# A change to a kernel

A Trainium2 kernel in Tile. Each change is traced through the code before it is run; then its result is given, and at the end why.

## The inputs

From the reference program:

~~~python
D_MODEL = 1024
BATCH = 1
SEQ = 2048
DEPTH = 1
HG_HEADS = 4
HG_KDIM = 128
HG_VDIM = 128
HG_WIDTH = HG_HEADS * HG_KDIM
CHUNK = 32
LRU_WIDTH = 512
LRU_BLOCKS = 8
LRU_BLOCK_DIM = LRU_WIDTH // LRU_BLOCKS
CONV_WIDTH = 4
LRU_C = 8.0
D_MIX = HG_WIDTH + LRU_WIDTH
D_IN = 4 * HG_WIDTH + 2 * LRU_WIDTH
D_FF = -(-8 * D_MODEL // (3 * 256)) * 256
EPS = 1e-6
kernel_name = 'hybrid_hgrn2_rglru_parallel_heads'
_drawn_inputs = setup_inputs
def setup_inputs(seed: int = 0) -> dict:
    key = jax.random.key(seed)
    ks = jax.random.split(key, 20)
    f32 = jnp.float32
    nrm = lambda k, shape, scale: (jax.random.normal(k, shape, f32) * scale)
    s_lru = jax.random.uniform(ks[12], (DEPTH, LRU_WIDTH), f32, 0.9, 0.999) ** (1.0 / LRU_C)
    return {
        'x': nrm(ks[0], (BATCH, SEQ, D_MODEL), 1.0),
        'mix_norm_w': 1.0 + nrm(ks[1], (DEPTH, D_MODEL), 0.02),
        'w_in': nrm(ks[2], (DEPTH, D_MODEL, D_IN), D_MODEL ** -0.5),
        'hg_lb': nrm(ks[3], (DEPTH + 1, HG_WIDTH), 0.5),
        'hg_norm_w': 1.0 + nrm(ks[4], (DEPTH, HG_VDIM), 0.02),
        'conv_w': nrm(ks[5], (DEPTH, CONV_WIDTH, LRU_WIDTH), CONV_WIDTH ** -0.5),
        'conv_b': nrm(ks[6], (DEPTH, LRU_WIDTH), 0.02),
        'lru_wa': nrm(ks[7], (DEPTH, LRU_BLOCKS, LRU_BLOCK_DIM, LRU_BLOCK_DIM), LRU_BLOCK_DIM ** -0.5),
        'lru_ba': nrm(ks[8], (DEPTH, LRU_WIDTH), 0.02),
        'lru_wx': nrm(ks[9], (DEPTH, LRU_BLOCKS, LRU_BLOCK_DIM, LRU_BLOCK_DIM), LRU_BLOCK_DIM ** -0.5),
        'lru_bx': nrm(ks[10], (DEPTH, LRU_WIDTH), 0.02),
        'lru_a': jnp.log(s_lru) - jnp.log1p(-s_lru),
        'w_out': nrm(ks[11], (DEPTH, D_MIX, D_MODEL), D_MIX ** -0.5),
        'ffn_norm_w': 1.0 + nrm(ks[13], (DEPTH, D_MODEL), 0.02),
        'w_gate_up': nrm(ks[14], (DEPTH, D_MODEL, 2 * D_FF), D_MODEL ** -0.5),
        'w_down': nrm(ks[15], (DEPTH, D_FF, D_MODEL), D_FF ** -0.5),
        'final_norm_w': 1.0 + nrm(ks[16], (D_MODEL,), 0.02),
    }
def setup_inputs(seed=0):
    import zlib
    import numpy as np
    out = dict(_drawn_inputs(seed))
    spreads = {}
    factors = {'mix_norm_w': 3.557,
     'hg_norm_w': 6.789,
     'lru_ba': 29.469,
     'lru_bx': 26.912,
     'ffn_norm_w': 11.897,
     'final_norm_w': 8.159,
     'conv_b': 3.298}
    for name, (base, spread) in spreads.items():
        noise = np.random.default_rng([zlib.crc32(name.encode()), seed]).standard_normal(out[name].shape)
        drawn = base * np.exp(spread * noise) if base else spread * noise
        out[name] = __import__('jax').numpy.asarray(drawn.astype(out[name].dtype))
    for name, factor in factors.items():
        out[name] = (out[name] * factor).astype(out[name].dtype)
    return out
~~~

## The kernel

This version passes the check below.

~~~python
from contextlib import ExitStack
import concourse.bass as bass
import concourse.tile as tile
from concourse import mybir
from concourse._compat import with_exitstack
from concourse.masks import make_identity
F32 = mybir.dt.float32
F32R = mybir.dt.float32r
AF = mybir.ActivationFunctionType
ALU = mybir.AluOpType
P = 128
SEQ = 2048
D = 1024
KT = D // P
HEADS = 4
NU = 4
DFF = 2816
NF = DFF // P
EPS = 1e-6
T = 1024
CW = 512
NC = T // CW
TPC = CW // P
NTT = T // P
SUB = 32
FG = 2
C_LB0, C_LB1, C_CONVW, C_CONVB, C_BA, C_BX, C_A = 0, 4, 8, 24, 28, 32, 36
N_COLS = 40
@with_exitstack
def hybrid_layer(ctx: ExitStack, tc: tile.TileContext, x, norm_w, cols, hg_norm_w, w_in, gate_w, w_out, w_gu, w_down, out):
    nc = tc.nc
    const = ctx.enter_context(tc.tile_pool(name="const", bufs=1))
    sb = ctx.enter_context(tc.tile_pool(name="sb", bufs=1))
    small = ctx.enter_context(tc.tile_pool(name="small", bufs=4))
    psp = ctx.enter_context(tc.tile_pool(name="ps", bufs=4, space=bass.MemoryType.PSUM))
    def f(t):
        return t.bitcast(F32)
    def page(nm, w=CW):
        return sb.tile([P, w], F32, tag="pg", name=nm, bufs=16)
    def late(nm):
        return sb.tile([P, CW], F32, tag="late", name=nm, bufs=6)
    def bank(nm):
        return psp.tile([P, CW], F32, tag="mm", name=nm)
    def aux(nm):
        return psp.tile([P, CW], F32, tag="aux", name=nm)
    ident = const.tile([P, P], F32, name="ident")
    make_identity(nc, ident)
    mask = const.tile([P, CW], F32, name="mask")
    nc.gpsimd.memset(mask, 1.0)
    nc.gpsimd.memset(mask.rearrange("p (n s) -> p n s", s=SUB)[:, :, 0:1], 0.0)
    sc_t = []
    for i in range(2):
        s = const.tile([P, TPC, P], F32, name=f"sct{i}")
        nc.gpsimd.memset(s, 0.0)
        sc_t.append(s)
    carry = const.tile([P, HEADS, P], F32, name="carry")
    nc.gpsimd.memset(carry, 0.0)
    hist = const.tile([P, NU, 3], F32, name="hist")
    nc.gpsimd.memset(hist, 0.0)
    hst = const.tile([P, NU], F32, name="hst")
    nc.gpsimd.memset(hst, 0.0)
    par = const.tile([P, N_COLS], F32, name="par")
    nc.sync.dma_start(out=par, in_=cols)
    hgw = const.tile([P, P], F32, name="hgw")
    nc.sync.dma_start(out=hgw, in_=hg_norm_w.partition_broadcast(P))
    gw = const.tile([P, 2, NU, P], F32, name="gw")
    nc.sync.dma_start(out=gw, in_=gate_w.rearrange("g u p e -> p g u e"))
    n4 = [0]
    def tiny(w=4):
        n4[0] += 1
        return const.tile([P, w], F32, name=f"tiny{n4[0]}")
    v = nc.vector
    mhalf = tiny()
    nc.gpsimd.memset(mhalf, -0.5)
    l0, l1 = par[:, C_LB0 : C_LB0 + 4], par[:, C_LB1 : C_LB1 + 4]
    lmax, le0, le1, lsum, lb, omlb, nomlb = (tiny() for _ in range(7))
    v.tensor_tensor(out=lmax, in0=l0, in1=l1, op=ALU.max)
    v.tensor_tensor(out=le0, in0=l0, in1=lmax, op=ALU.subtract)
    v.tensor_tensor(out=le1, in0=l1, in1=lmax, op=ALU.subtract)
    nc.scalar.activation(out=le0, in_=le0, func=AF.Exp)
    nc.scalar.activation(out=le1, in_=le1, func=AF.Exp)
    v.tensor_tensor(out=lsum, in0=le0, in1=le1, op=ALU.add)
    v.reciprocal(out=lsum, in_=lsum)
    v.tensor_tensor(out=lb, in0=le0, in1=lsum, op=ALU.mult)
    v.tensor_scalar(out=omlb, in0=lb, scalar1=-1.0, scalar2=1.0, op0=ALU.mult, op1=ALU.add)
    v.tensor_scalar(out=nomlb, in0=omlb, scalar1=-1.0, scalar2=None, op0=ALU.mult)
    za = par[:, C_A : C_A + 4]
    zabs, ze, zs, zs2, zp, zr, msp, nmsp = (tiny() for _ in range(8))
    v.tensor_scalar(out=zr, in0=za, scalar1=-1.0, scalar2=None, op0=ALU.mult)
    v.tensor_tensor(out=zabs, in0=za, in1=zr, op=ALU.max)
    nc.scalar.activation(out=ze, in_=zabs, func=AF.Exp, scale=-1.0)
    v.tensor_scalar(out=zr, in0=ze, scalar1=2.0, scalar2=None, op0=ALU.add)
    v.reciprocal(out=zr, in_=zr)
    v.tensor_tensor(out=zs, in0=ze, in1=zr, op=ALU.mult)
    v.tensor_tensor(out=zs2, in0=zs, in1=zs, op=ALU.mult)
    v.tensor_scalar(out=zp, in0=zs2, scalar1=1.0 / 15.0, scalar2=None, op0=ALU.mult)
    for c in (13.0, 11.0, 9.0, 7.0, 5.0, 3.0):
        v.scalar_tensor_tensor(out=zp, in0=zp, scalar=1.0 / c, in1=zs2, op0=ALU.add, op1=ALU.mult)
    v.scalar_tensor_tensor(out=zp, in0=zp, scalar=1.0, in1=zs, op0=ALU.add, op1=ALU.mult)
    v.tensor_scalar(out=zr, in0=za, scalar1=-1.0, scalar2=0.0, op0=ALU.mult, op1=ALU.max)
    v.scalar_tensor_tensor(out=zr, in0=zp, scalar=2.0, in1=zr, op0=ALU.mult, op1=ALU.add)
    v.tensor_scalar(out=msp, in0=zr, scalar1=8.0, scalar2=None, op0=ALU.mult)
    v.tensor_scalar(out=nmsp, in0=zr, scalar1=-8.0, scalar2=None, op0=ALU.mult)
    class Stream:
        def __init__(self, specs, depth):
            self.specs, self.depth, self.made, self.next = specs, depth, {}, 0
        def emit(self, i):
            src, nm = self.specs[i]
            raw = sb.tile([P, D], F32, tag="raw", name="raw_" + nm, bufs=2)
            nc.sync.dma_start(out=raw, in_=src)
            hi = sb.tile([P, D], F32R, tag="whi", name="whi_" + nm, bufs=5)
            lo = sb.tile([P, D], F32R, tag="wlo", name="wlo_" + nm, bufs=5)
            nc.scalar.copy(out=hi, in_=raw)
            v.tensor_tensor(out=lo, in0=raw, in1=f(hi), op=ALU.subtract)
            self.made[i] = (hi, lo)
        def take(self, n=1):
            res = []
            for i in range(self.next, self.next + n):
                if i not in self.made:
                    self.emit(i)
                res.append(self.made.pop(i))
            self.next += n
            return res
        def ahead(self, n):
            for i in range(self.next, min(self.next + n, len(self.specs))):
                if i not in self.made:
                    self.emit(i)
    specs = []
    for half in range(2):
        for s in range(24):
            specs.append((w_in[s], f"in{half}_{s}"))
        for c in range(NC):
            for s in range(8):
                specs.append((w_out[s], f"o{half}_{c}_{s}"))
        fs = 0
        pend = None
        for g0 in range(0, NF, FG):
            g = list(range(g0, min(g0 + FG, NF)))
            for j, ft in enumerate(g):
                specs.append((w_gu[ft], f"g{half}_{ft}"))
                specs.append((w_gu[NF + ft], f"u{half}_{ft}"))
                if j == 0 and pend:
                    specs += [(w_down[p], f"d{half}_{p}") for p in pend]
            pend = g
        specs += [(w_down[p], f"d{half}_{p}") for p in pend]
    ws = Stream(specs, 3)
    def wvec(i, nm):
        t = sb.tile([P, D], F32, tag="wb", name=nm, bufs=1)
        nc.sync.dma_start(out=t, in_=norm_w[i].partition_broadcast(P))
        return t
    def rstd_of(parts, nm):
        ss = small.tile([P, 2], F32, tag="ss", name="ss_" + nm)
        for i, p in enumerate(parts):
            junk = late("jk_%s_%d" % (nm, i))
            nc.scalar.activation(out=junk, in_=p, func=AF.Square, scale=1.0 / 32.0, accum_out=ss[:, i : i + 1])
        rs = small.tile([P, 1], F32, tag="rs", name="rs_" + nm)
        v.scalar_tensor_tensor(out=rs, in0=ss[:, 0:1], scalar=EPS, in1=ss[:, 1:2], op0=ALU.add, op1=ALU.add)
        nc.gpsimd.tensor_tensor(out=rs, in0=rs, in1=mhalf[:, 0:1], op=ALU.pow)
        return rs
    def split(dst, src):
        nc.scalar.copy(out=dst[0], in_=src)
        v.tensor_tensor(out=dst[1], in0=src, in1=f(dst[0]), op=ALU.subtract)
    def act_tile(nm):
        return sb.tile([P, 2, KT, CW], F32R, tag="actT", name=nm, bufs=2)
    def transpose_in(dst, tt, n, src, nm):
        ps = aux("tp_%s_%d" % (nm, n))
        for j in range(4):
            nc.tensor.transpose(out=ps[:, j * P : (j + 1) * P], in_=src[:, j * P : (j + 1) * P], identity=ident)
        split([dst[:, s, n * 4 : n * 4 + 4, tt * P : (tt + 1) * P] for s in range(2)], ps.rearrange("p (k t) -> p k t", t=P))
    def feat_mm(w, xt, nm):
        ps = bank(nm)
        whi, wlo = w
        for k in range(KT):
            hi, lo = xt[:, 0, k, :], xt[:, 1, k, :]
            ks = slice(k * P, (k + 1) * P)
            nc.tensor.matmul(ps, lhsT=whi[:, ks], rhs=hi, start=(k == 0), stop=False)
            nc.tensor.matmul(ps, lhsT=wlo[:, ks], rhs=hi, start=False, stop=False)
            nc.tensor.matmul(ps, lhsT=whi[:, ks], rhs=lo, start=False, stop=(k == KT - 1))
        return ps
    def tok_mm(w4, xt, tt, nm):
        ps = bank(nm)
        tsl = slice(tt * P, (tt + 1) * P)
        for k in range(KT):
            whi, wlo = w4[k // 2]
            ks = slice((k % 2) * CW, (k % 2 + 1) * CW)
            hi, lo = xt[:, 0, k, tsl], xt[:, 1, k, tsl]
            nc.tensor.matmul(ps, lhsT=hi, rhs=whi[:, ks], start=(k == 0), stop=False)
            nc.tensor.matmul(ps, lhsT=hi, rhs=wlo[:, ks], start=False, stop=False)
            nc.tensor.matmul(ps, lhsT=lo, rhs=whi[:, ks], start=False, stop=(k == KT - 1))
        return ps
    def hg_pre(h, psq, psf, nm):
        sq, sf, lg, b = page("sq" + nm), page("sf" + nm), page("lg" + nm), page("b" + nm)
        nc.scalar.activation(out=sq, in_=psq, func=AF.Sigmoid)
        nc.scalar.activation(out=sf, in_=psf, func=AF.Sigmoid)
        v.tensor_tensor(out=sq, in0=sq, in1=psq, op=ALU.mult)
        nc.scalar.activation(out=lg, in_=sf, func=AF.Ln, scale=omlb[:, h : h + 1], bias=lb[:, h : h + 1])
        v.tensor_scalar(out=sf, in0=sf, scalar1=nomlb[:, h : h + 1], scalar2=omlb[:, h : h + 1], op0=ALU.mult, op1=ALU.add)
        v.tensor_tensor_scan(out=b, data0=mask, data1=lg, initial=0.0, op0=ALU.mult, op1=ALU.add)
        b3 = b.rearrange("p (n s) -> p n s", s=SUB)
        eb, enb = page("eb" + nm), page("enb" + nm)
        nc.scalar.activation(out=eb, in_=b, func=AF.Exp)
        v.tensor_tensor(
            out=lg.rearrange("p (n s) -> p n s", s=SUB),
            in0=b3[:, :, SUB - 1 : SUB].broadcast_to([P, CW // SUB, SUB]),
            in1=b3,
            op=ALU.subtract,
        )
        nc.scalar.activation(out=lg, in_=lg, func=AF.Exp)
        nc.scalar.activation(out=enb, in_=b, func=AF.Exp, scale=-1.0)
        def q4(t):
            return t.rearrange("p (n j s) -> p n j s", j=4, s=SUB)
        eB = small.tile([P, 4, 4], F32, tag="eB", name="eB" + nm)
        v.tensor_copy(out=eB, in_=q4(eb)[:, :, :, SUB - 1])
        G = small.tile([P, 4, 4], F32, tag="G", name="G" + nm)
        v.tensor_copy(out=G[:, :, 2:3], in_=eB[:, :, 3:4])
        v.tensor_tensor(out=G[:, :, 1:2], in0=G[:, :, 2:3], in1=eB[:, :, 2:3], op=ALU.mult)
        v.tensor_tensor(out=G[:, :, 0:1], in0=G[:, :, 1:2], in1=eB[:, :, 1:2], op=ALU.mult)
        v.tensor_tensor(out=G[:, :, 3:4], in0=G[:, :, 0:1], in1=eB[:, :, 0:1], op=ALU.mult)
        def dec(j, n=1):
            return eB[:, :, j : j + 1].unsqueeze(3).broadcast_to([P, 4, n, SUB])
        QI, R = page("QI" + nm), page("R" + nm)
        qv, ev, qi, rv = q4(sq), q4(eb), q4(QI), q4(R)
        m = ALU.mult
        v.tensor_tensor(out=qi[:, :, 0:1], in0=qv[:, :, 0:1], in1=ev[:, :, 0:1], op=m)
        v.tensor_tensor(out=rv[:, :, 0:1], in0=qv[:, :, 1:2], in1=ev[:, :, 1:2], op=m)
        v.tensor_tensor(out=ev[:, :, 2:3], in0=qv[:, :, 2:3], in1=ev[:, :, 2:3], op=m)
        v.tensor_tensor(out=ev[:, :, 1:2], in0=qv[:, :, 3:4], in1=ev[:, :, 3:4], op=m)
        v.tensor_tensor(out=ev[:, :, 3:4], in0=ev[:, :, 1:2], in1=dec(2), op=m)
        v.tensor_tensor(out=rv[:, :, 1:3], in0=ev[:, :, 2:4], in1=dec(1, 2), op=m)
        v.tensor_tensor(out=qi[:, :, 1:4], in0=rv[:, :, 0:3], in1=dec(0, 3), op=m)
        KU = page("KU" + nm)
        kv, lv, uv = q4(sf), q4(lg), q4(KU)
        v.tensor_tensor(out=enb, in0=enb, in1=sf, op=m)
        v.tensor_tensor(out=uv[:, :, 3:4], in0=kv[:, :, 3:4], in1=lv[:, :, 3:4], op=m)
        v.tensor_tensor(out=lv[:, :, 0:3], in0=kv[:, :, 0:3], in1=lv[:, :, 0:3], op=m)
        v.tensor_tensor(
            out=uv[:, :, 0:3], in0=lv[:, :, 0:3], in1=G[:, :, 0:3].unsqueeze(3).broadcast_to([P, 4, 3, SUB]), op=m
        )
        return dict(QI=QI, R=R, W=eb, kd=enb, ks=lg, KU=KU, G=G)
    flip = [0]
    def hg_post(h, st, vt, nm):
        hs = slice(h * P, (h + 1) * P)
        QI, R, W, kd, ks, KU, G = (st[k] for k in ("QI", "R", "W", "kd", "ks", "KU", "G"))
        pk = aux("pk" + nm)
        for n in range(TPC):
            nc.tensor.transpose(out=pk[:, n * P : (n + 1) * P], in_=KU[:, n * P : (n + 1) * P], identity=ident)
        kut = late("kut" + nm)
        nc.scalar.copy(out=kut, in_=pk)
        pc = aux("pc" + nm)
        for n in range(TPC):
            o = n * P
            def sl(j, k=1):
                return slice(o + j * SUB, o + (j + k) * SUB)
            rhs_d = [QI[:, sl(0)], R[:, sl(0)], W[:, sl(2)], W[:, sl(1)]]
            rhs_o = [R[:, sl(0, 3)], W[:, sl(2, 2)], W[:, sl(1)]]
            for j in range(4):
                rows = slice(j * SUB, (j + 1) * SUB)
                nc.tensor.matmul(pc[rows, sl(j)], lhsT=kd[:, sl(j)], rhs=rhs_d[j], start=True, stop=True)
                if j < 3:
                    nc.tensor.matmul(pc[rows, sl(j + 1, 3 - j)], lhsT=ks[:, sl(j)], rhs=rhs_o[j], start=True, stop=True)
        sc = sc_t[flip[0] % 2]
        flip[0] += 1
        pc4 = pc.rearrange("p (n t) -> p n t", t=P)
        for i in range(4):
            rows, cs = slice(0, (i + 1) * SUB), slice(i * SUB, (i + 1) * SUB)
            v.tensor_copy(out=sc[rows, :, cs], in_=pc4[rows, :, cs])
        nc.gpsimd.affine_select(
            out=sc, in_=sc, pattern=[[0, TPC], [1, P]], compare_op=ALU.is_ge, fill=0.0, base=0, channel_multiplier=-1
        )
        pu = aux("pu" + nm)
        for n in range(TPC):
            nc.tensor.matmul(pu[:, n * P : (n + 1) * P], lhsT=kut[:, n * P : (n + 1) * P], rhs=vt[:, n, hs], start=True, stop=True)
        S = late("S" + nm)
        states = [carry[:, h, :]] + [S[:, n * P : (n + 1) * P] for n in range(TPC - 1)] + [carry[:, h, :]]
        po = aux("po" + nm)
        for n in range(TPC):
            ns = slice(n * P, (n + 1) * P)
            nc.tensor.matmul(po[:, ns], lhsT=QI[:, ns], rhs=states[n], start=True, stop=False)
            nc.tensor.matmul(po[:, ns], lhsT=sc[:, n, :], rhs=vt[:, n, hs], start=False, stop=True)
            v.scalar_tensor_tensor(
                out=states[n + 1], in0=states[n], scalar=G[:, n, 3:4], in1=pu[:, ns], op0=ALU.mult, op1=ALU.add
            )
        ss = small.tile([P, TPC], F32, tag="oss", name="oss" + nm)
        jk = late("ojk" + nm)
        for n in range(TPC):
            ns = slice(n * P, (n + 1) * P)
            nc.scalar.activation(out=jk[:, ns], in_=po[:, ns], func=AF.Square, scale=float(P) ** -0.5, accum_out=ss[:, n : n + 1])
        v.tensor_scalar(out=ss, in0=ss, scalar1=EPS, scalar2=None, op0=ALU.add)
        nc.gpsimd.tensor_tensor(out=ss, in0=ss, in1=mhalf, op=ALU.pow)
        v.tensor_tensor(
            out=vt[:, :, hs], in0=po.rearrange("p (n e) -> p n e", e=P), in1=ss.unsqueeze(2).broadcast_to([P, TPC, P]), op=ALU.mult
        )
        nc.gpsimd.tensor_tensor(
            out=vt[:, :, hs], in0=vt[:, :, hs], in1=hgw.unsqueeze(1).broadcast_to([P, TPC, P]), op=ALU.mult
        )
    def lru_pre(u, psx, psg, nm):
        xp = sb.tile([P, CW + 4], F32, tag="xp", name="xp" + nm, bufs=2)
        v.tensor_copy(out=xp[:, 0:3], in_=hist[:, u, :])
        nc.scalar.copy(out=xp[:, 3 : 3 + CW], in_=psx)
        nc.gpsimd.tensor_copy(out=hist[:, u, :], in_=xp[:, CW : CW + 3])
        gl = page("gl" + nm)
        nc.scalar.activation(out=gl, in_=psg, func=AF.Gelu_apprx_tanh)
        xc = page("xc" + nm)
        def cw(k):
            return par[:, C_CONVW + k * 4 + u : C_CONVW + k * 4 + u + 1]
        v.tensor_scalar(
            out=xc, in0=xp[:, 0:CW], scalar1=cw(0), scalar2=par[:, C_CONVB + u : C_CONVB + u + 1], op0=ALU.mult, op1=ALU.add
        )
        for k in range(1, 4):
            v.scalar_tensor_tensor(out=xc, in0=xp[:, k : k + CW], scalar=cw(k), in1=xc, op0=ALU.mult, op1=ALU.add)
        return gl, xc
    def lru_post(u, gl, xc, y, nm):
        pr, pi = aux("pr" + nm), aux("pi" + nm)
        nc.tensor.matmul(pr, lhsT=gw[:, 0, u, :], rhs=xc, start=True, stop=True)
        nc.tensor.matmul(pi, lhsT=gw[:, 1, u, :], rhs=xc, start=True, stop=True)
        r, ig, t = late("r" + nm), late("ig" + nm), late("t" + nm)
        us = slice(u, u + 1)
        nc.scalar.activation(out=r, in_=pr, func=AF.Sigmoid, bias=par[:, C_BA + u : C_BA + u + 1])
        nc.scalar.activation(out=ig, in_=pi, func=AF.Sigmoid, bias=par[:, C_BX + u : C_BX + u + 1])
        nc.scalar.activation(out=t, in_=r, func=AF.Tanh, scale=msp[:, us])
        nc.scalar.activation(out=r, in_=r, func=AF.Exp, scale=nmsp[:, us])
        nc.gpsimd.tensor_tensor(out=ig, in0=ig, in1=xc, op=ALU.mult)
        v.tensor_tensor(out=xc, in0=r, in1=r, op=ALU.mult)
        v.scalar_tensor_tensor(out=t, in0=xc, scalar=1.0, in1=t, op0=ALU.add, op1=ALU.mult)
        nc.scalar.activation(out=t, in_=t, func=AF.Sqrt)
        v.tensor_tensor(out=ig, in0=ig, in1=t, op=ALU.mult)
        v.tensor_tensor_scan(out=t, data0=r, data1=ig, initial=hst[:, us], op0=ALU.mult, op1=ALU.add)
        nc.gpsimd.tensor_copy(out=hst[:, us], in_=t[:, CW - 1 : CW])
        v.tensor_tensor(out=y[:, u, :], in0=t, in1=gl, op=ALU.mult)
    for half in range(2):
        t0 = half * T
        wmix = wvec(0, f"wmix{half}")
        ws.ahead(2)
        xt = []
        for c in range(NC):
            xn = act_tile(f"xn{half}_{c}")
            xt.append(xn)
            for tt in range(TPC):
                nm = f"x{half}_{c}_{tt}"
                r0 = t0 + c * CW + tt * P
                xs = []
                for n in range(2):
                    p = sb.tile([P, CW], F32, tag="xin", name=f"{nm}_{n}", bufs=4)
                    nc.sync.dma_start(out=p, in_=x[r0 : r0 + P, n * CW : (n + 1) * CW])
                    xs.append(p)
                rs = rstd_of(xs, nm)
                for n in range(2):
                    v.scalar_tensor_tensor(
                        out=xs[n], in0=xs[n], scalar=rs, in1=wmix[:, n * CW : (n + 1) * CW], op0=ALU.mult, op1=ALU.mult
                    )
                    transpose_in(xn, tt, n, xs[n], nm)
            if c == 0:
                wv = ws.take(4)
            vt = sb.tile([P, TPC, CW], F32, tag="big", name=f"v{half}_{c}", bufs=4)
            if c == 0:
                vts = []
            vts.append(vt)
            for tt in range(TPC):
                ps = tok_mm(wv, xn, tt, f"pv{half}_{c}_{tt}")
                nc.scalar.copy(out=vt[:, tt, :], in_=ps)
        ys = [sb.tile([P, NU, CW], F32, tag="big", name=f"y{half}_{c}", bufs=4) for c in range(NC)]
        pend = []
        for s in range(8):
            i = s // 2
            ws.ahead(2)
            wa, wb = ws.take(2)
            ws.ahead(2)
            for c in range(NC):
                nm = f"{half}_{s}_{c}"
                pa = feat_mm(wa, xt[c], "pa" + nm)
                pb = feat_mm(wb, xt[c], "pb" + nm)
                if s % 2 == 0:
                    st = hg_pre(i, pa, pb, nm)
                    nxt = lambda i=i, st=st, c=c, nm=nm: hg_post(i, st, vts[c], nm)
                else:
                    gl, xc = lru_pre(i, pa, pb, nm)
                    nxt = lambda i=i, gl=gl, xc=xc, c=c, nm=nm: lru_post(i, gl, xc, ys[c], nm)
                pend.append(nxt)
                if len(pend) > 1:
                    pend.pop(0)()
        wg = ws.take(4)
        mixes = []
        for c in range(NC):
            sgs = []
            for tt in range(TPC):
                ps = tok_mm(wg, xt[c], tt, f"pg{half}_{c}_{tt}")
                if pend:
                    pend.pop(0)()
                sg = page(f"sg{half}_{c}_{tt}")
                nc.scalar.activation(out=sg, in_=ps, func=AF.Silu)
                v.tensor_tensor(out=vts[c][:, tt, :], in0=vts[c][:, tt, :], in1=sg, op=ALU.mult)
            mx = act_tile(f"mx{half}_{c}")
            for tt in range(TPC):
                transpose_in(mx, tt, 0, vts[c][:, tt, :], f"o{half}_{c}_{tt}")
            for u in range(NU):
                split([mx[:, s, 4 + u, :] for s in range(2)], ys[c][:, u, :])
            mixes.append(mx)
        wffn = wvec(1, f"wffn{half}")
        hp = [[None, None] for _ in range(NTT)]
        ht = []
        for c in range(NC):
            for n in range(2):
                wo = ws.take(4)
                for tt in range(TPC):
                    g = c * TPC + tt
                    nm = f"h{half}_{g}_{n}"
                    xr = sb.tile([P, CW], F32, tag="xin", name="xr" + nm, bufs=4)
                    nc.sync.dma_start(out=xr, in_=x[t0 + g * P : t0 + (g + 1) * P, n * CW : (n + 1) * CW])
                    ps = tok_mm(wo, mixes[c], tt, "po" + nm)
                    hp[g][n] = page(nm)
                    v.tensor_tensor(out=hp[g][n], in0=xr, in1=ps, op=ALU.add)
            hn = act_tile(f"hn{half}_{c}")
            ht.append(hn)
            for tt in range(TPC):
                g = c * TPC + tt
                nm = f"hs{half}_{g}"
                rs = rstd_of(hp[g], nm)
                for n in range(2):
                    p = sb.tile([P, CW], F32, tag="xin", name=f"{nm}_{n}", bufs=4)
                    v.scalar_tensor_tensor(
                        out=p, in0=hp[g][n], scalar=rs, in1=wffn[:, n * CW : (n + 1) * CW], op0=ALU.mult, op1=ALU.mult
                    )
                    transpose_in(hn, tt, n, p, nm)
        wfin = wvec(2, f"wfin{half}")
        def down(tiles, gi, last):
            wd = ws.take(len(tiles))
            for g in range(NTT):
                for n in range(2):
                    ps = bank(f"pd{half}_{gi}_{g}_{n}")
                    tsl, nsl = slice(g * P, (g + 1) * P), slice(n * CW, (n + 1) * CW)
                    for j, a in enumerate(tiles):
                        whi, wlo = wd[j]
                        nc.tensor.matmul(ps, lhsT=a[:, 0, tsl], rhs=whi[:, nsl], start=(j == 0), stop=False)
                        nc.tensor.matmul(ps, lhsT=a[:, 0, tsl], rhs=wlo[:, nsl], start=False, stop=False)
                        nc.tensor.matmul(ps, lhsT=a[:, 1, tsl], rhs=whi[:, nsl], start=False, stop=(j == len(tiles) - 1))
                    v.tensor_tensor(out=hp[g][n], in0=hp[g][n], in1=ps, op=ALU.add)
                if last:
                    rs = rstd_of(hp[g], f"f{half}_{g}")
                    r0 = t0 + g * P
                    for n in range(2):
                        nsl = slice(n * CW, (n + 1) * CW)
                        v.scalar_tensor_tensor(
                            out=hp[g][n], in0=hp[g][n], scalar=rs, in1=wfin[:, nsl], op0=ALU.mult, op1=ALU.mult
                        )
                        nc.sync.dma_start(out=out[r0 : r0 + P, nsl], in_=hp[g][n])
        prev = None
        gi = 0
        for g0 in range(0, NF, FG):
            tiles = []
            for j, ft in enumerate(range(g0, min(g0 + FG, NF))):
                wa, wb = ws.take(2)
                at = sb.tile([P, 2, T], F32R, tag="big", name=f"a{half}_{ft}", bufs=4)
                tiles.append(at)
                for c in range(NC):
                    nm = f"{half}_{ft}_{c}"
                    pa = feat_mm(wa, ht[c], "fg" + nm)
                    pb = feat_mm(wb, ht[c], "fu" + nm)
                    st = sb.tile([P, CW + 4], F32, tag="xp", name="st" + nm, bufs=2)[:, 0:CW]
                    nc.scalar.activation(out=st, in_=pa, func=AF.Silu)
                    v.tensor_tensor(out=st, in0=st, in1=pb, op=ALU.mult)
                    split([at[:, s, c * CW : (c + 1) * CW] for s in range(2)], st)
                if j == 0 and prev:
                    down(prev, gi, False)
                    gi += 1
            prev = tiles
        down(prev, gi, True)
_INS = ["x", "norm_w", "cols", "hg_norm_w", "w_in", "gate_w", "w_out", "w_gu", "w_down"]
def _layout(i):
    import numpy as np
    a = {k: np.asarray(t) for k, t in i.items()}
    W = 512
    def by_rows(w):
        n = w.shape[1] // W
        w = w.reshape(4, 2, P, n, W).transpose(3, 0, 2, 1, 4)
        return w.reshape(n * 4, P, D)
    def by_cols(w):
        n = w.shape[1] // P
        return w.reshape(KT, P, n, P).transpose(2, 1, 0, 3).reshape(n, P, D)
    w = a["w_in"][0]
    q, f_, v_, g_, lx, lg = (w[:, j * W : (j + 1) * W] for j in range(6))
    units = [by_rows(v_)]
    for j in range(4):
        s = slice(j * P, (j + 1) * P)
        units += [by_cols(t[:, s]) for t in (q, f_, lx, lg)]
    units.append(by_rows(g_))
    def col(t):
        return t.reshape(-1, 4, P).transpose(2, 0, 1).reshape(P, -1)
    cols = np.concatenate(
        [col(t) for t in (a["hg_lb"], a["conv_w"][0], a["conv_b"], a["lru_ba"], a["lru_bx"], a["lru_a"])], axis=1
    )
    gate_w = np.zeros((2, NU, P, P), np.float32)
    for m, t in enumerate((a["lru_wa"][0], a["lru_wx"][0])):
        for b in range(8):
            o = (b % 2) * 64
            gate_w[m, b // 2, o : o + 64, o : o + 64] = t[b]
    return {
        "x": a["x"][0],
        "norm_w": np.stack([a["mix_norm_w"][0], a["ffn_norm_w"][0], a["final_norm_w"]]),
        "cols": cols,
        "hg_norm_w": a["hg_norm_w"][0],
        "w_in": np.concatenate(units, axis=0),
        "gate_w": gate_w,
        "w_out": by_rows(a["w_out"][0]),
        "w_gu": by_cols(a["w_gate_up"][0]),
        "w_down": a["w_down"][0].reshape(NF, P, D),
    }
def kernel(**inputs):
    import numpy as np
    import concourse.bacc as bacc
    from concourse.bass_utils import run_bass_kernel_spmd
    laid = _layout(inputs)
    nc = bacc.Bacc("TRN2", target_bir_lowering=False, num_devices=1, dynamic_dma_scratch_size=2048)
    arrays, args = {}, []
    for name in _INS:
        t = np.ascontiguousarray(laid[name])
        arrays["in_" + name] = t
        args.append(nc.dram_tensor("in_" + name, t.shape, mybir.dt.from_np(t.dtype), kind="ExternalInput").ap())
    o = nc.dram_tensor("out_h", (SEQ, D), mybir.dt.float32, kind="ExternalOutput").ap()
    with tile.TileContext(nc) as tc:
        hybrid_layer(tc, *args, o)
    r = run_bass_kernel_spmd(nc, [arrays], core_ids=[0])
    return r.results[0]["out_h"].reshape(1, SEQ, D)
~~~

## The check

Each version is built for the chip and then run in the instruction-level simulator with its race detector on. The run must end, and the outputs must be finite and agree with the reference within bounds. A version can fail by a data race, a semaphore race, a deadlock, NaN or inf, wrong values, a read of memory that it has not written, or a refusal by the build. The simulator fills memory that was never written with NaN and refuses most reads of bytes that still belong to an earlier tile. Tile gives a tile its slot at its first write; tiles of one tag take their slots in the order in which the code first writes them, while other ready work may be reordered; a deadlock over slots is found when the kernel is built. The race detector takes semaphore waits and drains, with what follows from them, as order. Queue order serves between TensorE's matmuls and transposes, except in the row-tile case below; on another engine it does not order a compute instruction's write after an earlier compute instruction's read, whatever the distance. It also counts as data races, when nothing orders them, two engines on one PSUM bank and 32-partition quadrant, reads included; two matmuls from different row tiles of one tiling mode into one bank and quadrant; and two Pool instructions in which different Q7 cores both read or both write the same 16 partitions, the cores being counted from each operand's start partition. A wait on an engine's compute instruction covers its earlier compute instructions. Most reads of SBUF or PSUM bytes last written under another tensor's name are refused, padding included.

## Change 1, to the kernel above

~~~diff
--- before.py
+++ after.py
@@ -24,10 +24,10 @@
 NTT = T // P
 SUB = 32
 FG = 2
-C_LB0, C_LB1, C_CONVW, C_CONVB, C_BA, C_BX, C_A = 0, 4, 8, 24, 28, 32, 36
-N_COLS = 40
+C_LB0, C_LB1, C_CONVW, C_CONVB, C_BA, C_BX, C_A, C_NW = 0, 4, 8, 24, 28, 32, 36, 40
+N_COLS = 48
 @with_exitstack
-def hybrid_layer(ctx: ExitStack, tc: tile.TileContext, x, norm_w, cols, hg_norm_w, w_in, gate_w, w_out, w_gu, w_down, out):
+def hybrid_layer(ctx: ExitStack, tc: tile.TileContext, x, x_t, norm_w, cols, hg_norm_w, w_in, gate_w, w_out, w_gu, w_down, out):
     nc = tc.nc
     const = ctx.enter_context(tc.tile_pool(name="const", bufs=1))
     sb = ctx.enter_context(tc.tile_pool(name="sb", bufs=1))
@@ -35,8 +35,8 @@
     psp = ctx.enter_context(tc.tile_pool(name="ps", bufs=4, space=bass.MemoryType.PSUM))
     def f(t):
         return t.bitcast(F32)
-    def page(nm, w=CW):
-        return sb.tile([P, w], F32, tag="pg", name=nm, bufs=16)
+    def page(nm, dt=F32):
+        return sb.tile([P, CW], dt, tag="pg", name=nm, bufs=16)
     def late(nm):
         return sb.tile([P, CW], F32, tag="late", name=nm, bufs=6)
     def bank(nm):
@@ -45,7 +45,7 @@
         return psp.tile([P, CW], F32, tag="aux", name=nm)
     ident = const.tile([P, P], F32, name="ident")
     make_identity(nc, ident)
-    mask = const.tile([P, CW], F32, name="mask")
+    mask = const.tile([P, CW], mybir.dt.bfloat16, name="mask")
     nc.gpsimd.memset(mask, 1.0)
     nc.gpsimd.memset(mask.rearrange("p (n s) -> p n s", s=SUB)[:, :, 0:1], 0.0)
     sc_t = []
@@ -53,8 +53,8 @@
         s = const.tile([P, TPC, P], F32, name=f"sct{i}")
         nc.gpsimd.memset(s, 0.0)
         sc_t.append(s)
-    carry = const.tile([P, HEADS, P], F32, name="carry")
-    nc.gpsimd.memset(carry, 0.0)
+    carry = const.tile([P, 2, HEADS, P], F32, name="carry")
+    nc.gpsimd.memset(carry[:, 0], 0.0)
     hist = const.tile([P, NU, 3], F32, name="hist")
     nc.gpsimd.memset(hist, 0.0)
     hst = const.tile([P, NU], F32, name="hst")
@@ -63,12 +63,19 @@
     nc.sync.dma_start(out=par, in_=cols)
     hgw = const.tile([P, P], F32, name="hgw")
     nc.sync.dma_start(out=hgw, in_=hg_norm_w.partition_broadcast(P))
-    gw = const.tile([P, 2, NU, P], F32, name="gw")
-    nc.sync.dma_start(out=gw, in_=gate_w.rearrange("g u p e -> p g u e"))
+    ones = const.tile([P, 1], F32, name="ones")
+    nc.gpsimd.memset(ones, 1.0)
+    graw = sb.tile([P, D], F32, tag="raw", name="graw", bufs=2)
+    nc.sync.dma_start(out=graw, in_=gate_w)
+    gwh = const.tile([P, D], F32R, name="gwh")
+    gwl = const.tile([P, D], F32R, name="gwl")
+    nc.scalar.copy(out=gwh, in_=graw)
+    nc.vector.tensor_tensor(out=gwl, in0=graw, in1=f(gwh), op=ALU.subtract)
+    tinies = const.tile([P, 17, 4], F32, name="tinies")
     n4 = [0]
-    def tiny(w=4):
+    def tiny():
         n4[0] += 1
-        return const.tile([P, w], F32, name=f"tiny{n4[0]}")
+        return tinies[:, n4[0] - 1, :]
     v = nc.vector
     mhalf = tiny()
     nc.gpsimd.memset(mhalf, -0.5)
@@ -197,7 +204,7 @@
         v.tensor_scalar(out=sf, in0=sf, scalar1=nomlb[:, h : h + 1], scalar2=omlb[:, h : h + 1], op0=ALU.mult, op1=ALU.add)
         v.tensor_tensor_scan(out=b, data0=mask, data1=lg, initial=0.0, op0=ALU.mult, op1=ALU.add)
         b3 = b.rearrange("p (n s) -> p n s", s=SUB)
-        eb, enb = page("eb" + nm), page("enb" + nm)
+        eb, nx = page("eb" + nm), page("nx" + nm)
         nc.scalar.activation(out=eb, in_=b, func=AF.Exp)
         v.tensor_tensor(
             out=lg.rearrange("p (n s) -> p n s", s=SUB),
@@ -205,65 +212,65 @@
             in1=b3,
             op=ALU.subtract,
         )
+        def q5(t):
+            return t.rearrange("p (n c h s) -> p n c h s", c=2, h=2, s=SUB)
+        def ha(t):
+            return t.rearrange("p (m h s) -> p m h s", h=2, s=SUB)
+        nc.scalar.activation(out=ha(nx)[:, :, 0, :], in_=ha(lg)[:, :, 0, :], func=AF.Exp, scale=-1.0)
+        nc.scalar.activation(out=ha(nx)[:, :, 1, :], in_=ha(b)[:, :, 1, :], func=AF.Exp, scale=-1.0)
         nc.scalar.activation(out=lg, in_=lg, func=AF.Exp)
-        nc.scalar.activation(out=enb, in_=b, func=AF.Exp, scale=-1.0)
-        def q4(t):
-            return t.rearrange("p (n j s) -> p n j s", j=4, s=SUB)
-        eB = small.tile([P, 4, 4], F32, tag="eB", name="eB" + nm)
-        v.tensor_copy(out=eB, in_=q4(eb)[:, :, :, SUB - 1])
-        G = small.tile([P, 4, 4], F32, tag="G", name="G" + nm)
-        v.tensor_copy(out=G[:, :, 2:3], in_=eB[:, :, 3:4])
-        v.tensor_tensor(out=G[:, :, 1:2], in0=G[:, :, 2:3], in1=eB[:, :, 2:3], op=ALU.mult)
-        v.tensor_tensor(out=G[:, :, 0:1], in0=G[:, :, 1:2], in1=eB[:, :, 1:2], op=ALU.mult)
-        v.tensor_tensor(out=G[:, :, 3:4], in0=G[:, :, 0:1], in1=eB[:, :, 0:1], op=ALU.mult)
-        def dec(j, n=1):
-            return eB[:, :, j : j + 1].unsqueeze(3).broadcast_to([P, 4, n, SUB])
-        QI, R = page("QI" + nm), page("R" + nm)
-        qv, ev, qi, rv = q4(sq), q4(eb), q4(QI), q4(R)
+        eB = small.tile([P, TPC, 4], F32, tag="eB", name="eB" + nm)
+        v.tensor_copy(out=eB, in_=eb.rearrange("p (n j s) -> p n j s", j=4, s=SUB)[:, :, :, SUB - 1])
+        G = small.tile([P, TPC, 4], F32, tag="G", name="G" + nm)
         m = ALU.mult
-        v.tensor_tensor(out=qi[:, :, 0:1], in0=qv[:, :, 0:1], in1=ev[:, :, 0:1], op=m)
-        v.tensor_tensor(out=rv[:, :, 0:1], in0=qv[:, :, 1:2], in1=ev[:, :, 1:2], op=m)
-        v.tensor_tensor(out=ev[:, :, 2:3], in0=qv[:, :, 2:3], in1=ev[:, :, 2:3], op=m)
-        v.tensor_tensor(out=ev[:, :, 1:2], in0=qv[:, :, 3:4], in1=ev[:, :, 3:4], op=m)
-        v.tensor_tensor(out=ev[:, :, 3:4], in0=ev[:, :, 1:2], in1=dec(2), op=m)
-        v.tensor_tensor(out=rv[:, :, 1:3], in0=ev[:, :, 2:4], in1=dec(1, 2), op=m)
-        v.tensor_tensor(out=qi[:, :, 1:4], in0=rv[:, :, 0:3], in1=dec(0, 3), op=m)
-        KU = page("KU" + nm)
-        kv, lv, uv = q4(sf), q4(lg), q4(KU)
-        v.tensor_tensor(out=enb, in0=enb, in1=sf, op=m)
-        v.tensor_tensor(out=uv[:, :, 3:4], in0=kv[:, :, 3:4], in1=lv[:, :, 3:4], op=m)
-        v.tensor_tensor(out=lv[:, :, 0:3], in0=kv[:, :, 0:3], in1=lv[:, :, 0:3], op=m)
+        v.tensor_copy(out=G[:, :, 1:2], in_=eB[:, :, 3:4])
+        v.tensor_tensor(out=G[:, :, 2:3], in0=eB[:, :, 2:3], in1=eB[:, :, 3:4], op=m)
+        v.tensor_tensor(out=G[:, :, 0:1], in0=G[:, :, 2:3], in1=eB[:, :, 1:2], op=m)
+        v.tensor_tensor(out=G[:, :, 3:4], in0=G[:, :, 0:1], in1=eB[:, :, 0:1], op=m)
+        def bc(t, j, w):
+            return t[:, :, j : j + 1].broadcast_to([P, TPC, w])
+        QI, W = page("QI" + nm), page("W" + nm)
+        qv, ev, nv, iv, wv = q5(sq), q5(eb), q5(nx), q5(QI), q5(W)
+        X, Y, A, B = 0, 1, 0, 1
+        v.tensor_tensor(out=ha(QI)[:, :, A], in0=ha(sq)[:, :, A], in1=ha(eb)[:, :, A], op=m)
+        v.tensor_tensor(out=wv[:, :, X, A], in0=qv[:, :, X, A], in1=nv[:, :, X, A], op=m)
+        v.tensor_tensor(out=wv[:, :, X, B], in0=qv[:, :, X, B], in1=ev[:, :, X, B], op=m)
+        v.tensor_tensor(out=ev[:, :, Y, A], in0=qv[:, :, Y, A], in1=nv[:, :, Y, A], op=m)
+        v.tensor_tensor(out=ev[:, :, Y, B], in0=qv[:, :, Y, B], in1=ev[:, :, Y, B], op=m)
+        v.tensor_tensor(out=iv[:, :, X, B], in0=wv[:, :, X, B], in1=bc(eB, 0, SUB), op=m)
+        v.tensor_tensor(out=iv[:, :, Y, B], in0=ev[:, :, Y, B], in1=bc(eB, 2, SUB), op=m)
+        hv = QI.rearrange("p (n c s) -> p n c s", c=2, s=2 * SUB)
+        wh = W.rearrange("p (n c s) -> p n c s", c=2, s=2 * SUB)
+        v.tensor_tensor(out=wh[:, :, Y], in0=hv[:, :, Y], in1=bc(eB, 1, 2 * SUB), op=m)
+        v.tensor_tensor(out=hv[:, :, Y], in0=wh[:, :, Y], in1=bc(eB, 0, 2 * SUB), op=m)
+        v.tensor_tensor(out=ha(nx)[:, :, A], in0=ha(sf)[:, :, A], in1=ha(lg)[:, :, A], op=m)
+        v.tensor_tensor(out=ha(nx)[:, :, B], in0=ha(sf)[:, :, B], in1=ha(nx)[:, :, B], op=m)
+        v.tensor_tensor(out=ha(lg)[:, :, B], in0=ha(sf)[:, :, B], in1=ha(lg)[:, :, B], op=m)
         v.tensor_tensor(
-            out=uv[:, :, 0:3], in0=lv[:, :, 0:3], in1=G[:, :, 0:3].unsqueeze(3).broadcast_to([P, 4, 3, SUB]), op=m
+            out=q5(lg)[:, :, :, A], in0=q5(nx)[:, :, :, A], in1=G[:, :, 0:2].unsqueeze(3).broadcast_to([P, TPC, 2, SUB]), op=m
         )
-        return dict(QI=QI, R=R, W=eb, kd=enb, ks=lg, KU=KU, G=G)
+        v.tensor_tensor(out=q5(lg)[:, :, X, B], in0=q5(lg)[:, :, X, B], in1=bc(G, 2, SUB), op=m)
+        return dict(QI=QI, W=W, Wy=eb, K=nx, KU=lg, G=G)
     flip = [0]
-    def hg_post(h, st, vt, nm):
+    def hg_mid(h, c, st, vt, nm):
         hs = slice(h * P, (h + 1) * P)
-        QI, R, W, kd, ks, KU, G = (st[k] for k in ("QI", "R", "W", "kd", "ks", "KU", "G"))
+        W, Wy, K, KU, G = (st[k] for k in ("W", "Wy", "K", "KU", "G"))
         pk = aux("pk" + nm)
         for n in range(TPC):
             nc.tensor.transpose(out=pk[:, n * P : (n + 1) * P], in_=KU[:, n * P : (n + 1) * P], identity=ident)
         kut = late("kut" + nm)
         nc.scalar.copy(out=kut, in_=pk)
         pc = aux("pc" + nm)
+        H = P // 2
         for n in range(TPC):
             o = n * P
-            def sl(j, k=1):
-                return slice(o + j * SUB, o + (j + k) * SUB)
-            rhs_d = [QI[:, sl(0)], R[:, sl(0)], W[:, sl(2)], W[:, sl(1)]]
-            rhs_o = [R[:, sl(0, 3)], W[:, sl(2, 2)], W[:, sl(1)]]
-            for j in range(4):
-                rows = slice(j * SUB, (j + 1) * SUB)
-                nc.tensor.matmul(pc[rows, sl(j)], lhsT=kd[:, sl(j)], rhs=rhs_d[j], start=True, stop=True)
-                if j < 3:
-                    nc.tensor.matmul(pc[rows, sl(j + 1, 3 - j)], lhsT=ks[:, sl(j)], rhs=rhs_o[j], start=True, stop=True)
+            nc.tensor.matmul(pc[0:H, o : o + P], lhsT=K[:, o : o + H], rhs=W[:, o : o + P], start=True, stop=True)
+            nc.tensor.matmul(pc[H:P, o + H : o + P], lhsT=K[:, o + H : o + P], rhs=Wy[:, o + H : o + P], start=True, stop=True)
         sc = sc_t[flip[0] % 2]
         flip[0] += 1
         pc4 = pc.rearrange("p (n t) -> p n t", t=P)
-        for i in range(4):
-            rows, cs = slice(0, (i + 1) * SUB), slice(i * SUB, (i + 1) * SUB)
-            v.tensor_copy(out=sc[rows, :, cs], in_=pc4[rows, :, cs])
+        v.tensor_copy(out=sc[0:H, :, 0:H], in_=pc4[0:H, :, 0:H])
+        v.tensor_copy(out=sc[:, :, H:P], in_=pc4[:, :, H:P])
         nc.gpsimd.affine_select(
             out=sc, in_=sc, pattern=[[0, TPC], [1, P]], compare_op=ALU.is_ge, fill=0.0, base=0, channel_multiplier=-1
         )
@@ -271,15 +278,20 @@
         for n in range(TPC):
             nc.tensor.matmul(pu[:, n * P : (n + 1) * P], lhsT=kut[:, n * P : (n + 1) * P], rhs=vt[:, n, hs], start=True, stop=True)
         S = late("S" + nm)
-        states = [carry[:, h, :]] + [S[:, n * P : (n + 1) * P] for n in range(TPC - 1)] + [carry[:, h, :]]
+        states = [carry[:, c % 2, h, :]] + [S[:, n * P : (n + 1) * P] for n in range(TPC - 1)] + [carry[:, 1 - c % 2, h, :]]
+        for n in range(TPC):
+            v.scalar_tensor_tensor(
+                out=states[n + 1], in0=states[n], scalar=G[:, n, 3:4], in1=pu[:, n * P : (n + 1) * P], op0=ALU.mult, op1=ALU.add
+            )
+        st["S"], st["sc"] = states, sc
+    def hg_post(h, st, vt, nm):
+        hs = slice(h * P, (h + 1) * P)
+        QI, S, sc = st["QI"], st["S"], st["sc"]
         po = aux("po" + nm)
         for n in range(TPC):
             ns = slice(n * P, (n + 1) * P)
-            nc.tensor.matmul(po[:, ns], lhsT=QI[:, ns], rhs=states[n], start=True, stop=False)
+            nc.tensor.matmul(po[:, ns], lhsT=QI[:, ns], rhs=S[n], start=True, stop=False)
             nc.tensor.matmul(po[:, ns], lhsT=sc[:, n, :], rhs=vt[:, n, hs], start=False, stop=True)
-            v.scalar_tensor_tensor(
-                out=states[n + 1], in0=states[n], scalar=G[:, n, 3:4], in1=pu[:, ns], op0=ALU.mult, op1=ALU.add
-            )
         ss = small.tile([P, TPC], F32, tag="oss", name="oss" + nm)
         jk = late("ojk" + nm)
         for n in range(TPC):
@@ -308,11 +320,16 @@
         )
         for k in range(1, 4):
             v.scalar_tensor_tensor(out=xc, in0=xp[:, k : k + CW], scalar=cw(k), in1=xc, op0=ALU.mult, op1=ALU.add)
-        return gl, xc
-    def lru_post(u, gl, xc, y, nm):
+        xh, xl = page("xh" + nm, dt=F32R), page("xl" + nm, dt=F32R)
+        split((xh, xl), xc)
+        return gl, xc, xh, xl
+    def lru_post(u, gl, xc, xh, xl, y, nm):
         pr, pi = aux("pr" + nm), aux("pi" + nm)
-        nc.tensor.matmul(pr, lhsT=gw[:, 0, u, :], rhs=xc, start=True, stop=True)
-        nc.tensor.matmul(pi, lhsT=gw[:, 1, u, :], rhs=xc, start=True, stop=True)
+        for m, pg in enumerate((pr, pi)):
+            gs = slice((m * NU + u) * P, (m * NU + u + 1) * P)
+            nc.tensor.matmul(pg, lhsT=gwh[:, gs], rhs=xh, start=True, stop=False)
+            nc.tensor.matmul(pg, lhsT=gwl[:, gs], rhs=xh, start=False, stop=False)
+            nc.tensor.matmul(pg, lhsT=gwh[:, gs], rhs=xl, start=False, stop=True)
         r, ig, t = late("r" + nm), late("ig" + nm), late("t" + nm)
         us = slice(u, u + 1)
         nc.scalar.activation(out=r, in_=pr, func=AF.Sigmoid, bias=par[:, C_BA + u : C_BA + u + 1])
@@ -329,12 +346,13 @@
         v.tensor_tensor(out=y[:, u, :], in0=t, in1=gl, op=ALU.mult)
     for half in range(2):
         t0 = half * T
-        wmix = wvec(0, f"wmix{half}")
-        ws.ahead(2)
         xt = []
         for c in range(NC):
             xn = act_tile(f"xn{half}_{c}")
             xt.append(xn)
+            direct = half == 0 and c == 0
+            if not direct:
+                dg, pbc = late(f"dg{half}_{c}"), aux(f"tpb{half}_{c}")
             for tt in range(TPC):
                 nm = f"x{half}_{c}_{tt}"
                 r0 = t0 + c * CW + tt * P
@@ -343,12 +361,29 @@
                     p = sb.tile([P, CW], F32, tag="xin", name=f"{nm}_{n}", bufs=4)
                     nc.sync.dma_start(out=p, in_=x[r0 : r0 + P, n * CW : (n + 1) * CW])
                     xs.append(p)
+                if direct and tt == 0:
+                    ws.ahead(1)
+                    wmix = wvec(0, "wmix")
+                    ws.ahead(2)
                 rs = rstd_of(xs, nm)
-                for n in range(2):
+                if direct:
+                    for n in range(2):
+                        v.scalar_tensor_tensor(
+                            out=xs[n], in0=xs[n], scalar=rs, in1=wmix[:, n * CW : (n + 1) * CW], op0=ALU.mult, op1=ALU.mult
+                        )
+                        transpose_in(xn, tt, n, xs[n], nm)
+                else:
+                    ts = slice(tt * P, (tt + 1) * P)
+                    nc.gpsimd.tensor_scalar(out=dg[:, ts], in0=ident, scalar1=rs, scalar2=None, op0=ALU.mult)
+                    nc.tensor.matmul(pbc[:, ts], lhsT=ones.broadcast_to([P, P]), rhs=dg[:, ts], start=True, stop=True)
+            if not direct:
+                for k in range(KT):
+                    p = sb.tile([P, CW], F32, tag="xin", name=f"xk{half}_{c}_{k}", bufs=4)
+                    nc.sync.dma_start(out=p, in_=x_t[k * P : (k + 1) * P, t0 + c * CW : t0 + (c + 1) * CW])
                     v.scalar_tensor_tensor(
-                        out=xs[n], in0=xs[n], scalar=rs, in1=wmix[:, n * CW : (n + 1) * CW], op0=ALU.mult, op1=ALU.mult
+                        out=p, in0=p, scalar=par[:, C_NW + k : C_NW + k + 1], in1=pbc, op0=ALU.mult, op1=ALU.mult
                     )
-                    transpose_in(xn, tt, n, xs[n], nm)
+                    split([xn[:, s, k, :] for s in range(2)], p)
             if c == 0:
                 wv = ws.take(4)
             vt = sb.tile([P, TPC, CW], F32, tag="big", name=f"v{half}_{c}", bufs=4)
@@ -360,6 +395,10 @@
                 nc.scalar.copy(out=vt[:, tt, :], in_=ps)
         ys = [sb.tile([P, NU, CW], F32, tag="big", name=f"y{half}_{c}", bufs=4) for c in range(NC)]
         pend = []
+        def run_pending():
+            for p in pend:
+                p.pop(0)()
+            pend[:] = [p for p in pend if p]
         for s in range(8):
             i = s // 2
             ws.ahead(2)
@@ -371,21 +410,22 @@
                 pb = feat_mm(wb, xt[c], "pb" + nm)
                 if s % 2 == 0:
                     st = hg_pre(i, pa, pb, nm)
-                    nxt = lambda i=i, st=st, c=c, nm=nm: hg_post(i, st, vts[c], nm)
+                    nxt = [
+                        lambda i=i, st=st, c=c, nm=nm: hg_mid(i, c, st, vts[c], nm),
+                        lambda i=i, st=st, c=c, nm=nm: hg_post(i, st, vts[c], nm),
+                    ]
                 else:
-                    gl, xc = lru_pre(i, pa, pb, nm)
-                    nxt = lambda i=i, gl=gl, xc=xc, c=c, nm=nm: lru_post(i, gl, xc, ys[c], nm)
+                    r = lru_pre(i, pa, pb, nm)
+                    nxt = [lambda i=i, r=r, c=c, nm=nm: lru_post(i, *r, ys[c], nm)]
+                run_pending()
                 pend.append(nxt)
-                if len(pend) > 1:
-                    pend.pop(0)()
         wg = ws.take(4)
         mixes = []
         for c in range(NC):
             sgs = []
             for tt in range(TPC):
                 ps = tok_mm(wg, xt[c], tt, f"pg{half}_{c}_{tt}")
-                if pend:
-                    pend.pop(0)()
+                run_pending()
                 sg = page(f"sg{half}_{c}_{tt}")
                 nc.scalar.activation(out=sg, in_=ps, func=AF.Silu)
                 v.tensor_tensor(out=vts[c][:, tt, :], in0=vts[c][:, tt, :], in1=sg, op=ALU.mult)
@@ -464,7 +504,7 @@
                     gi += 1
             prev = tiles
         down(prev, gi, True)
-_INS = ["x", "norm_w", "cols", "hg_norm_w", "w_in", "gate_w", "w_out", "w_gu", "w_down"]
+_INS = ["x", "x_t", "norm_w", "cols", "hg_norm_w", "w_in", "gate_w", "w_out", "w_gu", "w_down"]
 def _layout(i):
     import numpy as np
     a = {k: np.asarray(t) for k, t in i.items()}
@@ -485,21 +525,21 @@
     units.append(by_rows(g_))
     def col(t):
         return t.reshape(-1, 4, P).transpose(2, 0, 1).reshape(P, -1)
-    cols = np.concatenate(
-        [col(t) for t in (a["hg_lb"], a["conv_w"][0], a["conv_b"], a["lru_ba"], a["lru_bx"], a["lru_a"])], axis=1
-    )
-    gate_w = np.zeros((2, NU, P, P), np.float32)
+    cols = [col(t) for t in (a["hg_lb"], a["conv_w"][0], a["conv_b"], a["lru_ba"], a["lru_bx"], a["lru_a"])]
+    cols = np.concatenate(cols + [a["mix_norm_w"][0].reshape(KT, P).T], axis=1)
+    gate_w = np.zeros((P, 2, NU, P), np.float32)
     for m, t in enumerate((a["lru_wa"][0], a["lru_wx"][0])):
         for b in range(8):
             o = (b % 2) * 64
-            gate_w[m, b // 2, o : o + 64, o : o + 64] = t[b]
+            gate_w[o : o + 64, m, b // 2, o : o + 64] = t[b]
     return {
         "x": a["x"][0],
+        "x_t": a["x"][0].T,
         "norm_w": np.stack([a["mix_norm_w"][0], a["ffn_norm_w"][0], a["final_norm_w"]]),
         "cols": cols,
         "hg_norm_w": a["hg_norm_w"][0],
         "w_in": np.concatenate(units, axis=0),
-        "gate_w": gate_w,
+        "gate_w": gate_w.reshape(P, D),
         "w_out": by_rows(a["w_out"][0]),
         "w_gu": by_cols(a["w_gate_up"][0]),
         "w_down": a["w_down"][0].reshape(NF, P, D),
@@ -509,7 +549,7 @@
     import concourse.bacc as bacc
     from concourse.bass_utils import run_bass_kernel_spmd
     laid = _layout(inputs)
-    nc = bacc.Bacc("TRN2", target_bir_lowering=False, num_devices=1, dynamic_dma_scratch_size=2048)
+    nc = bacc.Bacc("TRN2", target_bir_lowering=False, num_devices=1, dynamic_dma_scratch_size=1024)
     arrays, args = {}, []
     for name in _INS:
         t = np.ascontiguousarray(laid[name])
~~~

### Trace

1. Hunks in order.
 - Constants: `C_NW` = 40, `N_COLS` 48; new input `x_t`.
 - `page` takes a dtype, tag `pg` stays at 16 slots of 2048 B.
 - `mask` becomes bf16; `carry` doubles; `gw` becomes `graw` (tag `raw`), `gwh`, `gwl`; `ones` is new; 16 small tiles become views of `tinies`.
 - `hg_pre`: new factors on `nx`, `W`, `QI`, `eb`, `lg`.
 - `hg_post` splits into `hg_mid` and `hg_post`; `pc` takes two matmuls per n.
 - `lru_pre`/`lru_post`: `xh`, `xl` and three-term products.
 - Input stage: `direct` path, else `dg` (tag `late`), `pbc` (tag `aux`), `x_t` loads (tag `xin`).
 - `run_pending` replaces the one-deep queue.
 - Host layouts for `cols`, `gate_w`, `x_t`; `dynamic_dma_scratch_size` 2048 to 1024.

2. Constants. Columns count 8+16+4+4+4+4 = 40, plus `reshape(KT, P).T` with 8, giving 48. `tiny()` is called 1+7+8 = 16 times against 17 rows, so indices 0 to 15 are in range. Each row is written before it is read, `mhalf` by its memset. `gate_w` flattens to (m, u, e), and `(m * NU + u) * P` picks the same block.

3. Is the gate algebra in `hg_pre` kept? Let A, B be the halves of a 64-token block, X, Y the two blocks. `nx` A is exp(b − bend), `nx` B is exp(−b). `wv` X A = q·exp(b − bend); K A, after `ha(sf)[:, :, A]` times the exponentiated `lg`, is k·exp(bend − b). The product is exp(b_t − b_s). K A with W X B (q·exp(b)) gives the decay from s through the end of A to t. K B (k·exp(−b)) with W X B is right too. W of Y is `hv[:, :, Y]` times `eB1`, measured from the end of XA, which suits both K halves of X.

4. Overwrites in `hg_pre`: `QI` A reads `eb` A first, before `ev[:, :, Y, A]` is replaced; the raw `nx` A is read by `wv` X A and `ev` Y A before `nx` becomes K. KU: X A needs eB1·eB2·eB3, which is `G[:, :, 0:1]`; Y A needs eB3 (`G` 1); X B needs eB2·eB3 (`G` 2). `G` 3 is the whole chunk's decay. All agree.

5. Can a masked product overflow? K B against W X A reaches exp of minus the log gates over 64 tokens. With a low bound near 0.1 and pre-activations of spread 3.6, the mean log gate is about −0.9, thus about exp(57) with a spread of about 7 in the exponent. fp32 ends near exp(88). Such a place is discarded by `affine_select` with `fill=0.0`, since t < s there. An output is not reached by it.

6. `pc`: rows 0:64 take all 128 columns, rows 64:128 only 64:128. The copies read `pc4[0:H, :, 0:H]` and `pc4[:, :, H:P]`, never the unwritten corner. Both matmuls use all 128 contraction rows, so one row tile. The partition halves are different quadrants, so `start=True` of one does not clear the other's bits.

7. State order. c=0 reads `carry[:, 0]` and writes `carry[:, 1]`; c=1 does the reverse, so the next half starts from index 0, the one memset. `run_pending` at s=1, c=0 runs post of (0,0), then mid of (0,1); the read of `carry[:, 0]` is issued ahead of its overwrite in program order, and Tile tracks that write-after-read.

8. Slots. `pg`: at s=0, c=1, 5 kept plus 8 new = 13 of 16; s=1, c=0: 6 plus 4 = 10; s=2, c=0: 4 plus 8 = 12. `late`: S, jk, r, ig, t = 5 of 6. `pbc` is one of four aux banks, filled by four matmuls before its reads. No slot cycle shows.

9. Input stage. `ones.broadcast_to([P, P])` against `dg` = diag(rs) gives rs[t] on every partition. The DVE op has one PSUM tensor input; the scalar is a `[P, 1]` in SBUF. `dg` on Pool reads only each core's own partitions, all starting at 0. `wmix` is read only where `direct` holds.

10. Space: growth is `gwh`+`gwl` 8192 for 4096, `carry` +2048, less 1024 for `mask`. Is there room? Tag pool `sb`: pg 32768, late 12288, raw 8192, whi 20480, wlo 20480, wb 4096, actT 2·32768 = 65536, xin 8192, xp 2·2064 = 4128, big 32768. Sum 208928 B per partition.

11. Const, unpadded: ident 512, mask 1024, sct 4096, carry 4096, hist 48, hst 16, par 192, hgw 512, ones 4, gwh 4096, gwl 4096, tinies 272 = 18964. Small: (8+4+64+64+16)·4 = 624. Total 228516 B with no padding; padding each tile to 32 B gives 228896.

12. The limit: the Trainium skill's SBUF page gives 224 KiB active per partition, less the DMA descriptor scratch. That is 229376 − 1024 = 228352. The total exceeds it by 164 B without padding, 544 with. As a check, the version before: const about 14080, sb 208960, small 896 = 223936 against 229376 − 2048 = 227328, which fits by 3392. Growth of 4960 against 3392 + 1024 = 4416 gives the same 544 shortfall. All three pools stay open in one `ExitStack`, so no bytes are reused between them.

13. Could something relieve it? Merging the small tiles and the smaller scratch are already counted, and every tag keeps its full `bufs`. How the builder rounds and whether the scratch counts byte for byte is not printed; on the stated size the sum is over.

14. Weighing: the algebra, slots and ordering close. The one place that does not close is the SBUF total, over by a few hundred bytes on every schedule and met at build. The forecast is a refusal for lack of space; the narrow margin and the evident fitting of sizes leave a real chance that it builds and then passes.

Verdict before the run: the build refuses it (chance of passing: 42 in 100).

### Result

The version was refused by the build.

~~~text
ValueError: Not enough space for pool "small" with 0.875 kb per partition, max_allocated=0 in MemoryType.SB. There was 0.1875 kb per partition left
  Pool allocated at kernel.py:34
  line 560, in kernel: hybrid_layer(tc, *args, o)
~~~

## Trying a fix

Steps 10 to 12 found this overrun. At the build, `small` asks 0.875 kb (896 B after rounding) and 0.1875 kb (192 B) remains, so 704 B are missing. The larger `carry` and the pair `gwh`, `gwl` set it off; one 2048 B slot of `late` covers it.

~~~diff
--- before.py
+++ after.py
@@ -39,5 +39,5 @@
         return sb.tile([P, CW], dt, tag="pg", name=nm, bufs=16)
     def late(nm):
-        return sb.tile([P, CW], F32, tag="late", name=nm, bufs=6)
+        return sb.tile([P, CW], F32, tag="late", name=nm, bufs=5)
     def bank(nm):
         return psp.tile([P, CW], F32, tag="mm", name=nm)
~~~

The cut returns 2048 B, so `small` fits with 1344 B over. In program order no more than three `late` tiles are live at once: `r`, `ig`, `t` in `lru_post`, or `S` beside `kut`, or `dg` beside a `jk`. Five slots should therefore not deadlock. `pg` is left whole because `hp` holds all 16. What remains is a fault hidden behind the build: the mixed-dtype scan, the broadcast `ones` operand, or overflow in masked places. Chance of passing: 77 in 100.

The patched version passed the check.

The run confirms that one 2048 B slot of `late` makes room for `small` and that no second fault stood behind the refusal for this check (not run on a chip). The patch cures the fault and keeps every part of change 1. It gives up one buffer of possible overlap between `late` tiles. The try's "`S` beside `kut`" is false in program order: the `pu` matmuls are the last to read `kut`, and `S` is first written after them, so the bound of three stands without that pair. `xin`, whose code holds two tiles at once, would free as much at `bufs=3` (not run).

## Why change 1 failed

The deciding rule is that all open pools share one partition: each tag counts its padded tile size times `bufs`, and the last pool must fit in what the others left. The partition size comes from the Trainium skill's SBUF page. Before change 1, `const` took 14080 B in padded tiles and `sb` the same 208960 B as now, which left more than `small` needs.

On a chip. The build refuses this version, so no program exists and nothing reaches a chip.

The trace in hindsight. The forecast was right, and by the true cause. The shortfall in step 12, "544 with" and "the same 544 shortfall", is false: the build is 704 B short. The limit of 228352 B is off by the same 160 B, since the message leaves room for 228192 B, and so are the 164 B without padding and, if the build held back as much there, the 3392 B by which the version before fits. The padded sum of 228896 B recounts correctly, so the gap lies in what the builder has available or reserves, which neither the code nor the message shows. Step 13's doubt about rounding is settled: the sum is over. Step 8 counts `S`, `jk`, `r`, `ig`, `t` as "5 of 6", but in program order `lru_post` runs after the `hg_post` beside it has finished with `S` and `jk`, so at most three are live. Step 5's mean log gate is a guess. The factor checks in steps 3 and 4 hold on the printed code, and the patched version, which keeps those lines, passed.

To carry over. When a change adds tiles to a kernel whose SBUF is nearly full, add every tag's padded size times `bufs` over all open pools, and treat any sum over the stated limit as a refusal. A sum just under it can be refused too, as this build had 160 B less than the stated size gives.
